# Down projection: product order of the first token block, and DMA loads and stores moved to the GpSimd queue

A Trainium2 kernel in Tile, reviewed for correctness before it was run.

## The reference

~~~python
import jax, jax.numpy as jnp
from jax import lax
import numpy as np
D_MODEL = 1024
BATCH = 1
SEQ = 2048
DEPTH = 1
DEC_BATCH = 8
DEC_SEQ = 16
PAST_LEN = 512
CHUNK = 64
M_HEADS = 4
M_HEAD_DIM = 128
M_WIDTH = M_HEADS * M_HEAD_DIM
A_Q_HEADS = 8
A_KV_HEADS = 2
A_HEAD_DIM = 64
A_GROUP = A_Q_HEADS // A_KV_HEADS
A_WIDTH = A_Q_HEADS * A_HEAD_DIM
KV_WIDTH = A_KV_HEADS * A_HEAD_DIM
MIX_WIDTH = M_WIDTH + A_WIDTH
IN_WIDTH = 4 * M_WIDTH + 2 * M_HEADS + A_WIDTH + 2 * KV_WIDTH
WINDOW = 128
WIN_CHUNKS = WINDOW // CHUNK
ROPE_THETA = 10000.0
D_FF = 2816
UP_WIDTH = 2 * D_FF
CONV_W = 3
LN_EPS = 1e-5
DEEPNORM_ALPHA = (2 * DEPTH) ** 0.25
DEEPNORM_BETA = (8 * DEPTH) ** -0.25
kernel_name = 'hybrid_mlstm_swa_convffn_stream_step'
def layer_norm(x, g, b):
    xf = x.astype(jnp.float32)
    mu = jnp.mean(xf, axis=-1, keepdims=True)
    var = jnp.mean(jnp.square(xf - mu), axis=-1, keepdims=True)
    y = (xf - mu) * lax.rsqrt(var + LN_EPS) * g.astype(jnp.float32) + b.astype(jnp.float32)
    return y.astype(x.dtype)
def head_norm(h, g):
    mu = jnp.mean(h, axis=-1, keepdims=True)
    var = jnp.mean(jnp.square(h - mu), axis=-1, keepdims=True)
    return (h - mu) * lax.rsqrt(var + LN_EPS) * g.astype(jnp.float32).reshape(M_HEADS, M_HEAD_DIM)
def rope(x, pos):
    half = x.shape[-1] // 2
    inv = ROPE_THETA ** (-jnp.arange(half, dtype=jnp.float32) / half)
    ang = pos.astype(jnp.float32)[:, None] * inv[None, :]
    cos = jnp.cos(ang)[:, None, :]
    sin = jnp.sin(ang)[:, None, :]
    xf = x.astype(jnp.float32)
    x1, x2 = xf[..., :half], xf[..., half:]
    return jnp.concatenate([x1 * cos - x2 * sin, x2 * cos + x1 * sin], axis=-1).astype(x.dtype)
def split_in(z):
    sizes = (M_WIDTH, M_WIDTH, M_WIDTH, M_WIDTH, M_HEADS, M_HEADS, A_WIDTH, KV_WIDTH, KV_WIDTH)
    idx = []
    acc = 0
    for s in sizes[:-1]:
        acc += s
        idx.append(acc)
    return jnp.split(z, idx, axis=-1)
def mlstm_chunkwise(q, k, v, logi, logf, C0, n0, m0, chunk):
    B, T, H, D = q.shape
    nc = T // chunk
    def vec_chunks(a):
        return a.astype(jnp.float32).reshape(B, nc, chunk, H, D).transpose(1, 0, 3, 2, 4)
    def gate_chunks(a):
        return a.reshape(B, nc, chunk, H).transpose(1, 0, 3, 2)
    causal = jnp.tril(jnp.ones((chunk, chunk), dtype=bool))
    def step(carry, inp):
        C, n, m = carry
        qc, kc, vc, li, lf = inp
        b = jnp.cumsum(lf, axis=-1)
        inter = b + m[..., None]
        dmat = jnp.where(causal, b[..., :, None] - b[..., None, :] + li[..., None, :], -jnp.inf)
        mt = jnp.maximum(inter, jnp.max(dmat, axis=-1))
        w_inter = jnp.exp(inter - mt)
        s = jnp.einsum('bhld,bhsd->bhls', qc, kc) * jnp.exp(dmat - mt[..., None])
        num = w_inter[..., None] * jnp.einsum('bhld,bhde->bhle', qc, C) + jnp.einsum('bhls,bhse->bhle', s, vc)
        den = w_inter * jnp.einsum('bhld,bhd->bhl', qc, n) + jnp.sum(s, axis=-1)
        h = num / jnp.maximum(jnp.abs(den), jnp.exp(-mt))[..., None]
        b_last = b[..., -1]
        g = b_last[..., None] - b + li
        m_new = jnp.maximum(b_last + m, jnp.max(g, axis=-1))
        decay = jnp.exp(b_last + m - m_new)
        wk = jnp.exp(g - m_new[..., None])
        C_new = decay[..., None, None] * C + jnp.einsum('bhl,bhld,bhle->bhde', wk, kc, vc)
        n_new = decay[..., None] * n + jnp.einsum('bhl,bhld->bhd', wk, kc)
        return (C_new, n_new, m_new), h
    carry0 = (C0.astype(jnp.float32), n0.astype(jnp.float32), m0.astype(jnp.float32))
    (C1, n1, m1), hs = lax.scan(step, carry0, (vec_chunks(q), vec_chunks(k), vec_chunks(v), gate_chunks(logi), gate_chunks(logf)))
    h = hs.transpose(1, 0, 3, 2, 4).reshape(B, T, H, D)
    return h, C1, n1, m1
def band_attend(q, k, v, mask, sinks):
    s = jnp.einsum('bnlkgd,bnskd->bnkgls', q, k, preferred_element_type=jnp.float32) * (A_HEAD_DIM ** -0.5)
    if mask is not None:
        s = jnp.where(mask, s, -jnp.inf)
    sink = sinks.astype(jnp.float32).reshape(A_KV_HEADS, A_GROUP)[None, None, :, :, None, None]
    mx = jnp.maximum(jnp.max(s, axis=-1, keepdims=True), sink)
    p = jnp.exp(s - mx)
    p = p / (jnp.sum(p, axis=-1, keepdims=True) + jnp.exp(sink - mx))
    o = jnp.einsum('bnkgls,bnskd->bnlkgd', p.astype(v.dtype), v, preferred_element_type=jnp.float32)
    return o.astype(v.dtype)
def swa_prompt(q, k, v, sinks):
    B, T = q.shape[0], q.shape[1]
    nc = T // CHUNK
    qc = q.reshape(B, nc, CHUNK, A_KV_HEADS, A_GROUP, A_HEAD_DIM)
    pad = ((0, 0), (WIN_CHUNKS * CHUNK, 0), (0, 0), (0, 0))
    kp = jnp.pad(k, pad).reshape(B, nc + WIN_CHUNKS, CHUNK, A_KV_HEADS, A_HEAD_DIM)
    vp = jnp.pad(v, pad).reshape(B, nc + WIN_CHUNKS, CHUNK, A_KV_HEADS, A_HEAD_DIM)
    kb = jnp.concatenate([kp[:, j:j + nc] for j in range(WIN_CHUNKS + 1)], axis=2)
    vb = jnp.concatenate([vp[:, j:j + nc] for j in range(WIN_CHUNKS + 1)], axis=2)
    band = (WIN_CHUNKS + 1) * CHUNK
    valid = (jnp.arange(nc)[:, None] + jnp.arange(band)[None, :] // CHUNK - WIN_CHUNKS) >= 0
    o = band_attend(qc, kb, vb, valid[None, :, None, None, None, :], sinks)
    return o.reshape(B, T, A_WIDTH)
def swa_step(q, k, v, k_cache, v_cache, sinks):
    B, T = q.shape[0], q.shape[1]
    qc = q.reshape(B, 1, T, A_KV_HEADS, A_GROUP, A_HEAD_DIM)
    kb = jnp.concatenate([k_cache.astype(k.dtype), k], axis=1)[:, None]
    vb = jnp.concatenate([v_cache.astype(v.dtype), v], axis=1)[:, None]
    o = band_attend(qc, kb, vb, None, sinks)
    return o.reshape(B, T, A_WIDTH)
def conv_ffn(h, conv_prev, w_up, w_conv, b_conv, w_down):
    T = h.shape[1]
    u = h @ w_up
    ext = jnp.concatenate([conv_prev.astype(u.dtype), u], axis=1)
    c = b_conv + sum(ext[:, j:j + T] * w_conv[j] for j in range(CONV_W))
    a, g = jnp.split(c, 2, axis=-1)
    return (jax.nn.silu(g) * a) @ w_down, ext[:, -(CONV_W - 1):]
def trunk_layer(x, pos, C0, n0, m0, k_cache, v_cache, conv_prev, mchunk,
                w_in, b_igate, b_fgate, g_mlstm_norm, attn_sinks, w_out, ln1_g, ln1_b,
                w_up, w_conv, b_conv, w_down, ln2_g, ln2_b):
    B, T, _ = x.shape
    qm, km, vm, om, ip, fp, qa, ka, va = split_in(x @ w_in)
    qm = qm.reshape(B, T, M_HEADS, M_HEAD_DIM)
    km = km.reshape(B, T, M_HEADS, M_HEAD_DIM) * (M_HEAD_DIM ** -0.5)
    vm = vm.reshape(B, T, M_HEADS, M_HEAD_DIM)
    logi = ip.astype(jnp.float32) + b_igate.astype(jnp.float32)
    logf = jax.nn.log_sigmoid(fp.astype(jnp.float32) + b_fgate.astype(jnp.float32))
    hm, C1, n1, m1 = mlstm_chunkwise(qm, km, vm, logi, logf, C0, n0, m0, mchunk)
    og = jax.nn.sigmoid(om.astype(jnp.float32)).reshape(B, T, M_HEADS, M_HEAD_DIM)
    hm = (og * head_norm(hm, g_mlstm_norm)).reshape(B, T, M_WIDTH).astype(x.dtype)
    qa = rope(qa.reshape(B, T, A_Q_HEADS, A_HEAD_DIM), pos)
    ka = rope(ka.reshape(B, T, A_KV_HEADS, A_HEAD_DIM), pos)
    va = va.reshape(B, T, A_KV_HEADS, A_HEAD_DIM)
    if k_cache is None:
        ha = swa_prompt(qa, ka, va, attn_sinks)
        k_rows, v_rows = ka[:, -WINDOW:], va[:, -WINDOW:]
    else:
        ha = swa_step(qa, ka, va, k_cache, v_cache, attn_sinks)
        k_rows, v_rows = ka, va
    mix = jnp.concatenate([hm, ha], axis=-1) @ w_out
    h = layer_norm(DEEPNORM_ALPHA * x + mix, ln1_g, ln1_b)
    f, conv_rows = conv_ffn(h, conv_prev, w_up, w_conv, b_conv, w_down)
    y = layer_norm(DEEPNORM_ALPHA * h + f, ln2_g, ln2_b)
    return y, (C1, n1, m1, k_rows, v_rows, conv_rows)
def setup_inputs(seed: int = 0) -> dict:
    key = jax.random.key(seed)
    ks = jax.random.split(key, 24)
    def nrm(k, shape, scale):
        return jax.random.normal(k, shape, jnp.float32) * scale
    return {
        'x_prompt': nrm(ks[0], (BATCH, SEQ, D_MODEL), 1.0),
        'x_sample': nrm(ks[1], (DEC_BATCH, DEC_SEQ, D_MODEL), 1.0),
        'state_mlstm_C': nrm(ks[2], (DEPTH, DEC_BATCH, M_HEADS, M_HEAD_DIM, M_HEAD_DIM), 0.3),
        'state_mlstm_n': nrm(ks[3], (DEPTH, DEC_BATCH, M_HEADS, M_HEAD_DIM), 0.3),
        'state_mlstm_m': nrm(ks[4], (DEPTH, DEC_BATCH, M_HEADS), 1.0),
        'cache_swa_k': nrm(ks[5], (DEPTH, DEC_BATCH, WINDOW, A_KV_HEADS, A_HEAD_DIM), 1.0),
        'cache_swa_v': nrm(ks[6], (DEPTH, DEC_BATCH, WINDOW, A_KV_HEADS, A_HEAD_DIM), 1.0),
        'state_conv': nrm(ks[7], (DEPTH, DEC_BATCH, CONV_W - 1, UP_WIDTH), 1.0),
        'w_in': nrm(ks[8], (DEPTH, D_MODEL, IN_WIDTH), D_MODEL ** -0.5),
        'b_igate': nrm(ks[9], (DEPTH, M_HEADS), 0.1),
        'b_fgate': jnp.linspace(3.0, 6.0, M_HEADS, dtype=jnp.float32)[None, :] + nrm(ks[10], (DEPTH, M_HEADS), 0.1),
        'g_mlstm_norm': 1.0 + nrm(ks[11], (DEPTH, M_WIDTH), 0.02),
        'attn_sinks': nrm(ks[12], (DEPTH, A_Q_HEADS), 0.5),
        'w_out': nrm(ks[13], (DEPTH, MIX_WIDTH, D_MODEL), MIX_WIDTH ** -0.5 * DEEPNORM_BETA),
        'ln1_g': 1.0 + nrm(ks[14], (DEPTH, D_MODEL), 0.02),
        'ln1_b': nrm(ks[15], (DEPTH, D_MODEL), 0.02),
        'w_up': nrm(ks[16], (DEPTH, D_MODEL, UP_WIDTH), D_MODEL ** -0.5),
        'w_conv': nrm(ks[17], (DEPTH, CONV_W, UP_WIDTH), CONV_W ** -0.5),
        'b_conv': nrm(ks[18], (DEPTH, UP_WIDTH), 0.02),
        'w_down': nrm(ks[19], (DEPTH, D_FF, D_MODEL), D_FF ** -0.5 * DEEPNORM_BETA),
        'ln2_g': 1.0 + nrm(ks[20], (DEPTH, D_MODEL), 0.02),
        'ln2_b': nrm(ks[21], (DEPTH, D_MODEL), 0.02),
    }
def reference(x_prompt, x_sample, state_mlstm_C, state_mlstm_n, state_mlstm_m, cache_swa_k, cache_swa_v,
              state_conv, w_in, b_igate, b_fgate, g_mlstm_norm, attn_sinks, w_out, ln1_g, ln1_b,
              w_up, w_conv, b_conv, w_down, ln2_g, ln2_b):
    bp, tp = x_prompt.shape[0], x_prompt.shape[1]
    bs, ts = x_sample.shape[0], x_sample.shape[1]
    pos_p = jnp.arange(tp, dtype=jnp.int32)
    pos_s = PAST_LEN + jnp.arange(ts, dtype=jnp.int32)
    hp, hs = x_prompt, x_sample
    sp, ss = [], []
    for l in range(DEPTH):
        w = (w_in[l], b_igate[l], b_fgate[l], g_mlstm_norm[l], attn_sinks[l], w_out[l], ln1_g[l], ln1_b[l],
             w_up[l], w_conv[l], b_conv[l], w_down[l], ln2_g[l], ln2_b[l])
        hp, st_p = trunk_layer(hp, pos_p,
                               jnp.zeros((bp, M_HEADS, M_HEAD_DIM, M_HEAD_DIM), jnp.float32),
                               jnp.zeros((bp, M_HEADS, M_HEAD_DIM), jnp.float32),
                               jnp.zeros((bp, M_HEADS), jnp.float32),
                               None, None,
                               jnp.zeros((bp, CONV_W - 1, UP_WIDTH), hp.dtype),
                               CHUNK, *w)
        hs, st_s = trunk_layer(hs, pos_s, state_mlstm_C[l], state_mlstm_n[l], state_mlstm_m[l],
                               cache_swa_k[l], cache_swa_v[l], state_conv[l], ts, *w)
        sp.append(st_p)
        ss.append(st_s)
    P = [jnp.stack([s[i] for s in sp]) for i in range(6)]
    S = [jnp.stack([s[i] for s in ss]) for i in range(6)]
    return (hp, hs, P[0], P[1], P[2], P[3], P[4], P[5], S[0], S[1], S[2], S[3], S[4], S[5])
_drawn_inputs = setup_inputs
def setup_inputs(seed=0):
    import zlib
    import numpy as np
    out = dict(_drawn_inputs(seed))
    spreads = {}
    factors = {'g_mlstm_norm': 21.665,
     'attn_sinks': 200.0,
     'ln1_g': 2.758,
     'ln1_b': 2.75,
     'b_conv': 6.948,
     'ln2_g': 25.864,
     'ln2_b': 24.016,
     'cache_swa_k': 6.852,
     'cache_swa_v': 5.457}
    for name, (base, spread) in spreads.items():
        noise = np.random.default_rng([zlib.crc32(name.encode()), seed]).standard_normal(out[name].shape)
        drawn = base * np.exp(spread * noise) if base else spread * noise
        out[name] = __import__('jax').numpy.asarray(drawn.astype(out[name].dtype))
    for name, factor in factors.items():
        out[name] = (out[name] * factor).astype(out[name].dtype)
    return out
~~~

## The kernel before

This version passed the check below.

Parts that the change does not touch are left out, as marked.

~~~python
from contextlib import ExitStack
import numpy as np
import concourse.bass as bass
import concourse.tile as tile
from concourse import mybir
F32 = mybir.dt.float32
F32R = mybir.dt.float32r
AF = mybir.ActivationFunctionType
ALU = mybir.AluOpType
AX = mybir.AxisListType
P = 128
D = 1024
KD = D // P
SEQ = 2048
DB = 8
DS = 16
NPT = SEQ // P
NT = NPT + 1
TOK = NT * P
MH = 4
FF = 2816
NFF = FF // P
NUP = 2 * NFF
EPS = 1e-5
ALPHA = 2.0 ** 0.25
KSCALE = float(np.float32(128.0 ** -0.5))
NEG = -1e30
RING = 3
XBUFS = 10
BLOCKS = [[16, 0, 1], [2, 3, 4, 5], [6, 7, 8, 9], [10, 11, 12, 13], [14, 15]]
FBLOCKS = [[0, 1, 2, 3, 4, 5], [6, 7, 8, 9, 10, 11], [12, 13, 14, 15, 16]]
ORDER = ((0, 6), (0, 2), (0, 5), (1, 1), (0, 3), (1, 7), (0, 4))
SUMS = (6, 5, 7, 3)
AHEAD = 6
NK2 = NFF // 2
DORDER = (1, 4, 6, 2, 5, 7, 3)
DLAST = (1, 4, 6, 2, 5, 3, 7)
DUNITS = [range(k, min(k + 2, NK2)) for k in range(0, NK2, 2)]
def _consts():
    c = {}
    c["ident"] = np.eye(P, dtype=np.float32)
    l = np.arange(P)
    c["mcau"] = np.where(l[:, None] <= l[None, :], 0.0, NEG).astype(np.float32)
    c["mblk"] = np.where((l[:, None] <= l[None, :]) & (l[:, None] // DS == l[None, :] // DS), 0.0, NEG).astype(np.float32)
    ch = l[:, None] // 64
    kc = l[None, :] // 64
    own = np.where(kc <= ch, 0.0, NEG)
    prev = np.where(kc >= ch, 0.0, NEG)
    c["mswa"] = np.stack([np.concatenate([prev, own], 1), np.concatenate([own, prev], 1)], 1).astype(np.float32)
    half = 32
    inv = (np.float32(10000.0) ** (-np.arange(half, dtype=np.float32) / np.float32(half))).astype(np.float32)
    pos = np.concatenate([np.arange(SEQ), 512 + np.tile(np.arange(DS), DB)]).astype(np.float32)
    ang = (pos[:, None] * inv[None, :]).astype(np.float32)
    rp = np.stack([np.cos(ang), np.sin(ang)], 1).astype(np.float32)
# ... lines 55 to 73 left out
def _layout(i):
# ... lines 75 to 91 left out
    a["wup"] = f("w_up")[0].reshape(KD, P, NUP, P).transpose(2, 1, 0, 3)
    a["wdn"] = f("w_down")[0].reshape(NFF, P, D)
    a["cw"] = np.concatenate([f("w_conv")[0].reshape(3, NUP, P), f("b_conv")[0].reshape(1, NUP, P)], 0).transpose(2, 1, 0)
    a["sconv"] = f("state_conv")[0].reshape(DB, 2, NUP, P).transpose(3, 2, 0, 1)
    a["kcT"] = f("cache_swa_k")[0].reshape(DB, P, P).transpose(2, 0, 1)
    a["vc"] = f("cache_swa_v")[0].reshape(DB, P, P).transpose(1, 0, 2)
    c0 = f("state_mlstm_C")[0].transpose(2, 1, 0, 3)
    n0 = f("state_mlstm_n")[0].transpose(2, 1, 0)[..., None]
    a["cn0"] = np.concatenate([c0, n0], -1)
    a["m0"] = f("state_mlstm_m")[0].T
    gb = np.concatenate([f("b_fgate")[0], f("b_igate")[0]])
# ... lines 103 to 110 left out
OUTS = {
# ... lines 112 to 115 left out
def _results(r):
    C = np.ascontiguousarray
# ... lines 118 to 158 left out
class Prog:
    def __init__(self, tc, a):
        self.tc, self.nc, self.a = tc, tc.nc, a
    def pool(self, name, bufs=1, space=None, **kw):
        if space is not None:
            kw["space"] = space
        return self.tc.tile_pool(name=name, bufs=bufs, **kw)
# ... lines 166 to 174 left out
    def run(self):
        PS = bass.MemoryType.PSUM
        nb = len(BLOCKS)
        with ExitStack() as es:
            def enter(*a, **k):
# ... lines 180 to 194 left out
            self.specs = self.w_specs()
            for b in range(nb):
                chains.weave(self.with_sums(b, self.i_block(b)))
                self.i_done = b + 1
            close(mcm)
            self.mp, mcm = enter("osb")
            self.o_setup()
            for b in range(nb - 1):
                chains.weave(self.o_block(b))
            chains.until(NPT - 1)
# ... lines 205 to 209 left out
            self.f_setup()
            dense = self.o_block(nb - 1)
            first = self.f_hT(0)
            next(first)
            n = 0
            for i, _ in enumerate(dense):
                if i >= 2:
                    next(first, None)
                if i == 16:
                    self.f_tokens(0, 1, "t1", "t3", 7, "t2", 6)
                if i >= 22 and n < AHEAD:
                    self.f_next()
                    n += 1
# ... lines 223 to 225 left out
            close(xcm)
            self.f2, f2cm = enter("f2sb")
            self.f_ups(n)
            close(f2cm)
            self.f2, f2cm = enter("dsb")
            self.f_downs()
            for cm in (f2cm, fpcm, fcm):
                close(cm)
    def setup(self):
        nc, a, cp, dp = self.nc, self.a, self.cp, self.dp
        self.ident = cp.tile([P, P], F32, name="ident")
        self.eps = cp.tile([P, 1], F32, name="eps")
        nc.vector.memset(self.eps, EPS)
        self.mhalf = cp.tile([P, 8], F32, name="mhalf")
        nc.vector.memset(self.mhalf, -0.5)
        self.zqk = [dp.tile([8, P, P * len(b)], F32, name=f"zqk{i}") for i, b in enumerate(BLOCKS)]
        self.zv = [dp.tile([P, 512], F32, name=f"zv{t}") for t in range(NT)]
        self.zog = [dp.tile([P, 512], F32, name=f"zog{t}") for t in range(NT)]
        self.zqa = [dp.tile([P, 512], F32, name=f"zqa{t}") for t in range(NT)]
        self.zkv = [dp.tile([P, 256], F32, name=f"zkv{t}") for t in range(NT)]
        self.zmix = [dp.tile([KD, P, P * len(b)], F32, name=f"zmix{i}") for i, b in enumerate(BLOCKS)]
        self.zh = [dp.tile([P, D], F32, name=f"zh{t}") for t in range(NT)]
        self.zw = [dp.tile([4, P, 1024], F32, name=f"zw{j}") for j in range(NFF)]
        self.zc = [dp.tile([P, 2, len(FBLOCKS[0]) * P], F32, name=f"zc{j}") for j in range(NFF)]
        self.zt = dp.tile([2, NK2, P, D], F32, name="zt")
        self.zf = [dp.tile([NFF, P, len(b) * P], F32, name=f"zf{i}") for i, b in enumerate(FBLOCKS)]
    def w_split(self, src, s0, s1, parts=1, pool=None):
        wp, n = self.wp, s0 * s1
        raw = wp.tile([P, 1024], F32, name="wraw", tag="wraw", bufs=4)
        if pool is None:
            hi = wp.tile([P, 1024], F32R, name="whi", tag="whi", bufs=5)
            lo = wp.tile([P, 1024], F32R, name="wlo", tag="wlo", bufs=5)
        else:
            hi = pool.tile([P, 1024], F32R, name="dhi", tag="dhi", bufs=3)
            lo = pool.tile([P, 1024], F32R, name="dlo", tag="dlo", bufs=3)
# ... lines 261 to 280 left out
    def x_slice(self, b, k):
        nc, nb = self.nc, len(BLOCKS)
        W = len(BLOCKS[b % nb]) * P
        if b == 0 and k % 2:
            raw = self.wp.tile([P, 1024], F32, name="xraw", tag="wraw", bufs=4)
        else:
            raw = self.xp.tile([P, 512], F32, name="xraw", tag="xraw", bufs=3)
        if b < nb:
            c0 = sum(len(x) for x in BLOCKS[:b]) * P
            nc.sync.dma_start(raw[:, :W], self.a["xT"][:, k, c0:c0 + W])
        else:
            if k == 0:
                for t in BLOCKS[b - nb]:
                    self.chains.until(t)
            nc.sync.dma_start(raw[:, :W], self.zmix[b - nb][k])
        h = self.xp.tile([P, 512], F32R, name="xh", tag="xh", bufs=XBUFS)
        l = self.xp.tile([P, 512], F32R, name="xl", tag="xl", bufs=XBUFS)
        nc.scalar.copy(h[:, :W], raw[:, :W])
        (nc.gpsimd if b and k % 2 else nc.vector).tensor_sub(l[:, :W], raw[:, :W], h[:, :W].bitcast(F32))
        self.xs.setdefault(b, []).append((h, l))
    def group(self, b, tiles, u0, N, last):
        xs = self.xs[b]
        un = [self.unit(u0 + u) for u in range(4)]
        rounds = [[i] for i in range(len(tiles))]
        if last:
            rounds = rounds[:-2] + [rounds[-2] + rounds[-1]]
        for r in rounds:
            ps = {i: self.dps.tile([P, 512], F32, name="dps", tag="dps") for i in r}
            for k in range(KD):
# ... lines 310 to 314 left out
                if r is rounds[-1]:
                    if k % 2:
                        self.unit(u0 + 4 + k // 2)
                    if last and b + 1 < 2 * len(BLOCKS):
                        self.x_slice(b + 1, k)
            for i in r:
                yield 0, i, ps[i]
    def i_block(self, b):
        nc = self.nc
        tiles = BLOCKS[b]
        n = len(tiles)
        W = n * P
        u0 = 24 * b
# ... lines 328 to 332 left out
        for ft in range(8):
            wh, wl = self.unit(u0 + ft)
            self.unit(u0 + ft + 2)
            if b == 0 and ft == 2:
                self.i_setup()
                self.t_setup()
            ps = self.dps.tile([P, 512], F32, name="dps", tag="dps")
# ... lines 340 to 348 left out
        self.gates[b] = ip_g = self.tp.tile([P, 4, 8], F32, name="gates", tag="gates", bufs=2)
        for g in range(4):
            for cost, ti, ps in self.group(b, tiles, u0 + 8 + 4 * g, 512 if g else 264, g == 3):
                yield cost
                if ps is None:
                    continue
                t = tiles[ti]
                if g == 0:
                    nc.scalar.copy(ip_g[:, ti, :], ps[:, :8])
# ... lines 358 to 363 left out
                    nc.scalar.copy(ev[:, :512], ps)
                    nc.sync.dma_start(self.zv[t], ev[:, :512])
                elif g == 2:
                    ev = self.zev()
                    nc.scalar.activation(ev[:, :512], ps, AF.Tanh, scale=0.5)
                    nc.vector.scalar_tensor_tensor(ev[:, :512], ev[:, :512], 1.0, self.gm, op0=ALU.add, op1=ALU.mult)
                    nc.sync.dma_start(self.zog[t], ev[:, :512])
                else:
                    self.rope(ps, 8, t, self.zqa[t])
    def with_sums(self, b, dense):
        mine = range(b * 3, min(b * 3 + 3, NK2))
        for i, cost in enumerate(dense):
            yield cost
            if i % 48 == 40 and i // 48 < len(mine):
                self.d_sums(mine[i // 48])
    def d_sums(self, k):
        nc, V = self.nc, self.nc.vector
        x, y = [self.mp.tile([P, D], F32, name=n, tag=n, bufs=1) for n in ("tx", "ty")]
        nc.sync.dma_start(x, self.a["wdn"][k])
        nc.sync.dma_start(y, self.a["wdn"][NK2 + k])
        l, r = slice(0, 512), slice(512, D)
        V.tensor_sub(x[:, l], x[:, r], x[:, l])
        V.tensor_sub(x[:, r], y[:, r], x[:, r])
        V.tensor_sub(y[:, r], y[:, r], x[:, l])
        V.tensor_sub(y[:, l], y[:, l], y[:, r])
        nc.sync.dma_start(self.zt[0, k], x)
        nc.sync.dma_start(self.zt[1, k], y)
    def rope(self, ps, nh, t, dst):
        nc, ip = self.nc, self.mp
        src = ps.rearrange("p (h s d) -> p h s d", h=nh, s=2)
        cos = self.ropet[:, t, 0:1, :].rearrange("p (a o) d -> p a o d", a=1).to_broadcast([P, nh, 2, 32])
        sin = self.ropet[:, t, 1:2, :].rearrange("p (a o) d -> p a o d", a=1).to_broadcast([P, nh, 2, 32])
        B = ip.tile([P, 512], F32, name="rb", tag="rb", bufs=1)
        A = self.zev()
        v = lambda x: x[:, :nh * 64].rearrange("p (h s d) -> p h s d", h=nh, s=2)
        nc.vector.tensor_mul(v(A), src, cos)
        nc.vector.tensor_mul(v(B), src, sin)
        nc.gpsimd.tensor_sub(v(A)[:, :, 0], v(A)[:, :, 0], v(B)[:, :, 1])
        nc.gpsimd.tensor_add(v(A)[:, :, 1], v(A)[:, :, 1], v(B)[:, :, 0])
        nc.sync.dma_start(dst, A[:, :nh * 64])
    def zev(self):
        return self.mp.tile([P, 512], F32, name="zev", tag="zev", bufs=3)
    def i_setup(self):
        nc, a, ip = self.nc, self.a, self.mp
        self.ropet = ip.tile([P, NT, 2, 32], F32, name="ropet", tag="ropet", bufs=1)
        nc.sync.dma_start(self.ropet, a["rope"])
        self.gm = ip.tile([P, 512], F32, name="gm", tag="gm", bufs=1)
        nc.sync.dma_start(self.gm, a["gm"].to_broadcast([P, 512]))
        nc.vector.tensor_scalar_mul(self.gm, self.gm, 0.5)
    def bank(self, shape, name):
        return self.tps.tile(shape, F32, name=name, tag="tb")
    def t_setup(self):
        nc, a, tp = self.nc, self.a, self.tp
        def ld(n):
            t = self.one("k_" + n, list(a[n].shape))
            nc.sync.dma_start(t, a[n])
            return t
# ... lines 421 to 435 left out
        for i in range(2):
            for l, n, src, sh in ((self.ae, "ae", oz, [100, P]), (self.me, "me", oz, [100, P]), (self.re, "re", dz, [100, MH, P])):
                t = self.one(f"{n}{i}", sh, F32R)
                nc.vector.tensor_copy(t, src)
                l.append(t)
        self.kh, self.kl = [self.one(n, [P, RING, P], F32R) for n in ("kringh", "kringl")]
        self.vv = self.one("vring", [P, RING, 2, 2, 64], F32R)
        self.C = self.work("C", [P, MH, 129], bufs=2)
        nc.vector.memset(self.C, 0.0)
        self.mc = self.one("mc0", [MH, 1])
        nc.vector.memset(self.mc, 0.0)
    def one(self, n, sh, dt=F32):
        return self.tp.tile(sh, dt, name=n, tag=n, bufs=1)
    def work(self, tag, sh, dt=F32, bufs=1, name=None):
        return self.tp.tile(sh, dt, name=name or tag, tag=tag, bufs=bufs)
    def gate_logs(self, b):
        nc, tp = self.nc, self.tp
        n = len(BLOCKS[b])
        g = tp.tile([P, 4, 8], F32, name="g1", tag="g1", bufs=2)
        nc.vector.tensor_add(g[:, :n], self.gates[b][:, :n], self.gb.rearrange("p (o m) -> p o m", o=1).to_broadcast([P, n, 8]))
        x = g[:, :n, 0:4]
        w = [tp.tile([P, 4, 4], F32, name=f"gl{i}", tag=f"gl{i}", bufs=1)[:, :n] for i in range(5)]
        e, d, s, s2, p = w
        V = nc.vector
# ... lines 460 to 483 left out
    def hilo_rhs(self, re, M):
# ... lines 485 to 488 left out
        bc = lambda r: r.rearrange("p (o m) -> p o m", o=1).to_broadcast([MH, MH, P])
        nc.gpsimd.tensor_tensor(re[0:4], bc(h.bitcast(F32)), self.delta, op=ALU.mult)
        nc.gpsimd.tensor_tensor(re[96:100], bc(l), self.delta, op=ALU.mult)
    def emt_row(self, b, M):
        y = self.row("y")
# ... lines 494 to 508 left out
    def m_chain(self):
# ... lines 510 to 513 left out
        for t in range(NPT):
# ... lines 515 to 523 left out
            pend = None
            if t + 1 < NPT and self.i_done > self.place(t + 1)[0]:
                pend = self.m_rows(t + 1, *self.place(t + 1))
            yield 300, 8000
# ... lines 528 to 531 left out
    def m_rows(self, t, b, ti):
        V = self.nc.vector
# ... lines 534 to 546 left out
    def m_load(self, t, b, ti):
# ... lines 548 to 551 left out
        nc.sync.dma_start(v1[:, :, :P], self.zv[t].rearrange("p (h e) -> p h e", h=MH))
        nc.gpsimd.memset(v1[:, :, P:129], 1.0)
        og = self.work("og", [P, MH, P])
        nc.sync.dma_start(og, self.zog[t].rearrange("p (h e) -> p h e", h=MH))
# ... lines 556 to 584 left out
    def m_norm(self, num, emt, og):
        nc = self.nc
        V = nc.vector
# ... lines 588 to 603 left out
        V.tensor_scalar_add(q, q, EPS)
        nc.gpsimd.tensor_tensor(s, q, self.mhalf[:, :MH], op=ALU.pow)
        V.tensor_mul(s, s, r)
        for h in range(MH):
# ... lines 608 to 620 left out
    def m_tile(self, t, b, ti, ae, me, re, y):
        nc = self.nc
        V = nc.vector
# ... lines 624 to 628 left out
        kt = self.m_ktok(qk)
        nc.gpsimd.tensor_mul(qk[:, 0:4], qk[:, 0:4], wi)
        kw = self.work("kw", [P, MH, P])
        V.tensor_mul(kw, kt, dt[:, :, P - 1:P].to_broadcast([P, MH, P]))
# ... lines 633 to 672 left out
    def swa(self, t):
        nc = self.nc
        V = nc.vector
# ... lines 676 to 691 left out
        N = nk * P
# ... lines 693 to 695 left out
        for kvh in range(2):
# ... lines 697 to 714 left out
            V.reciprocal(sm, sm)
            nc.gpsimd.tensor_mul(sc[:, :, :N], sc[:, :, :N], sm.rearrange("p (h o) -> p h o", o=1).to_broadcast([P, 4, N]))
            scs.append(sc)
        yield 2600, 7500
# ... lines 719 to 738 left out
    def t_sample(self):
        nc, a = self.nc, self.a
        V = nc.vector
# ... lines 742 to 753 left out
        V.tensor_tensor_scan(M, self.seg[:, 2], ar, 0.0, op0=ALU.add, op1=ALU.max)
        ms = self.one("r_ms", [MH, DB])
        V.tensor_add(ms, bc[:, DS - 1::DS], M[:, DS - 1::DS])
        nc.sync.dma_start(a["m_s"], ms)
# ... lines 758 to 776 left out
        for q in qm:
            nc.gpsimd.memset(q, 0.0)
        yield 1900, 6000
        num = []
        last = lambda w, h, b0, n: w[:, h, DS - 1::DS].rearrange("p (b o) -> p b o", o=1)[:, b0:b0 + n].to_broadcast([P, n, 129])
        for j in range(2):
            ps = self.bank([P, 2, 129], "pnum")
            for i in range(2):
# ... lines 785 to 791 left out
                for bb in range(DB):
                    nc.tensor.matmul(ps[:, i], q[:, bb * P:(bb + 1) * P], cn[:, bb], start=False, stop=bb == DB - 1)
                nc.gpsimd.tensor_mul(cn, cn, last(wi, h, 0, DB))
                for i3, b0 in enumerate((0, 3, 6)):
                    nb = min(3, DB - b0)
                    vw = self.work(("qh", "ql")[i3 % 2], [P, nb, 129], name="vws")
                    V.tensor_mul(vw, v1[:, h:h + 1, :].to_broadcast([P, nb, 129]), last(dt, h, b0, nb))
                    pc = self.bank([P, 3, 129], "pcs")
                    nc.tensor.matmul(pc[:, :nb].rearrange("p b e -> p (b e)"), ktok[:, h], vw.rearrange("p b e -> p (b e)"), start=True, stop=True)
                    V.tensor_add(cn[:, b0:b0 + nb], cn[:, b0:b0 + nb], pc[:, :nb])
                nc.sync.dma_start(a["cn_s"][:, h], cn)
                yield 4000, 3500
# ... lines 804 to 809 left out
    def swa_sample(self):
        nc, a = self.nc, self.a
        V = nc.vector
# ... lines 813 to 816 left out
        V.tensor_copy(qs.rearrange("p b (j l) -> p j b l", j=4), pq.rearrange("p j (b l) -> p j b l", b=DB))
        ks = self.work("ql", [P, P], name="ks")
        V.tensor_copy(ks, pk)
        yield 550, 3500
        mix = self.work("mixa", [P, 4, P])
        NK = P + DS
        HB = DB // 2
        sk = self.sinkx.to_broadcast([P, HB])
        for half in range(2):
# ... lines 826 to 834 left out
            for b0 in (0, 2):
                ps = self.bank([P, 2, NK], "pscs")
                for i in range(2):
                    b = half * HB + b0 + i
                    for kvh in range(2):
                        rs = slice(64 * kvh, 64 * kvh + 64)
                        nc.tensor.matmul(ps[rs, i, :P], qs[rs, b], kc[rs, b0 + i], start=True, stop=True)
                        nc.tensor.matmul(ps[rs, i, P:], qs[rs, b], ks[rs, b * DS:(b + 1) * DS], start=True, stop=True)
                V.tensor_reduce(mx[:, b0:b0 + 2], ps, axis=AX.X, op=ALU.max)
                V.tensor_copy(sc[:, b0:b0 + 2], ps)
# ... lines 845 to 851 left out
            V.reciprocal(sm, sm)
            nc.gpsimd.tensor_mul(sc, sc, sm.rearrange("p (b o) -> p b o", o=1).to_broadcast([P, HB, NK]))
            yield 2700, 6500
            pts = self.work("pth", [P, 2, HB, P], name="pts")
# ... lines 856 to 881 left out
    def stats(self, y):
        nc = self.nc
        V = nc.vector
        st = self.wp.tile([P, 2, 6], F32, name="lst", tag="lst", bufs=2)
        mv = self.wp.tile([P, 2], F32, name="lmv", tag="lmv", bufs=2)
        s = self.wp.tile([P, 2], F32, name="lsc", tag="lsc", bufs=2)
# ... lines 888 to 890 left out
        V.tensor_scalar_add(s[:, 1:2], mv[:, 1:2], EPS)
        nc.gpsimd.tensor_tensor(s[:, 0:1], s[:, 1:2], self.mhalf[:, 0:1], op=ALU.pow)
        return mv, s
    def norm(self, y, g, bb):
        nc = self.nc
        V = nc.vector
# ... lines 897 to 899 left out
        V.tensor_mul(y, y, g)
        nc.gpsimd.tensor_add(y, y, bb)
    def o_setup(self):
        self.ln1 = []
        for n in ("ln1_g", "ln1_b"):
            t = self.mp.tile([P, D], F32, name="o_" + n, tag="o_" + n)
            self.nc.sync.dma_start(t, self.a[n].to_broadcast([P, D]))
            self.ln1.append(t)
    def o_block(self, b):
        nc, nb = self.nc, len(BLOCKS)
        tiles = BLOCKS[b]
        ys = []
        for t in tiles:
            y = self.mp.tile([P, D], F32, name="ymix", tag="ymix", bufs=4)
            nc.sync.dma_start(y, self.a["x"][t])
            ys.append(y)
        for hf in range(2):
            c = slice(hf * 512, hf * 512 + 512)
            for cost, ti, ps in self.group(nb + b, tiles, 24 * nb + 8 * b + 4 * hf, 512, hf == 1):
                yield cost
                if ps is None:
                    continue
                y = ys[ti]
                nc.vector.scalar_tensor_tensor(y[:, c], y[:, c], ALPHA, ps, op0=ALU.mult, op1=ALU.add)
                if hf:
                    self.norm(y, *self.ln1)
                    nc.sync.dma_start(self.zh[tiles[ti]], y)
    def f_setup(self):
        nc, a, fp = self.nc, self.a, self.fp
        one = lambda n, sh, dt=F32: fp.tile(sh, dt, name=n, tag=n, bufs=1)
        self.cw = one("cw", [P, NUP, 4])
        nc.sync.dma_start(self.cw, a["cw"])
        nc.vector.tensor_scalar_mul(self.cw[:, :NFF], self.cw[:, :NFF], 0.5)
        self.sconv = one("sconv", [P, 2, NFF, DB, 2])
        nc.sync.dma_start(self.sconv, a["sconv"].rearrange("p (v j) b r -> p v j b r", v=2))
        self.prev = one("prev", [P, 2, NFF, 2])
        nc.vector.memset(self.prev, 0.0)
        self.convs = one("convs", [P, 2, NFF, DB, 2])
        self.hraw, self.hc, self.wr, self.wc = {}, {}, {}, {}
        self.slot, self.made = 0, 0
        nb = len(FBLOCKS)
        pairs = [(b, j) for b in range(nb) for j in range(NFF)]
        self.seq = [(0, 0, 1), (0, 0, 7)]
        for g in range(len(pairs)):
            self.seq += [(*pairs[g + d], s) for d, s in ORDER if g + d < len(pairs)]
    def f_hT(self, b):
        nc, fp = self.nc, self.fp
        self.hraw[b] = R = fp.tile([P, KD, 768], F32, name="hraw", tag="hraw", bufs=1)
        tiles = FBLOCKS[b]
        hs = {}
        tags = ["hst", "hst"] + (["hh7", "hl7", "hh6", "hl6"] if b == 0 else [])
        def load(ti):
            if ti < len(tiles):
                tag = tags[ti] if ti < len(tags) else "hst"
                hs[ti] = fp.tile([P, D], F32, name="hst", tag=tag, bufs=2 if tag == "hst" else 1)
                nc.sync.dma_start(hs[ti], self.zh[tiles[ti]])
        for ti in range(len(tags)):
            load(ti)
        yield
        for ti in range(len(tiles)):
            for i in range(2):
                ps = self.fup.tile([P, 4, P], F32, name="fht", tag="fht", bufs=2)
# ... lines 962 to 967 left out
    def f_tokens(self, b, *steps):
        V = self.nc.vector
        R, W = self.hraw[b], len(FBLOCKS[b]) * P
# ... lines 971 to 973 left out
        for s in steps:
# ... lines 975 to 982 left out
            else:
                pool = self.fp if s in (1, 7, 6) else self.f2
                hi = pool.tile([P, 4, 384], F32R, name=f"hh{s}", tag=f"hh{s}", bufs=1)
                lo = pool.tile([P, 4, 384], F32R, name=f"hl{s}", tag=f"hl{s}", bufs=1)
                self.split(hi[:, :, :h], lo[:, :, :h], src[s])
                self.hc[b, s] = hi[:, :, :h], lo[:, :, :h]
    def f_slot(self, dt=F32R):
        self.slot = (self.slot + 1) % 2
        return self.wp.tile([P, KD, P], dt, name="uw", tag=("whi", "wlo")[self.slot], bufs=5)
    def f_raw(self, b, j):
        nc = self.nc
        v, g = [self.wp.tile([P, KD, P], F32, name=n, tag="wraw", bufs=4) for n in ("wv", "wg")]
# ... lines 995 to 1000 left out
    def f_next(self):
# ... lines 1002 to 1006 left out
        if s == 1:
            if (b, j) not in self.wr:
                self.f_raw(b, j)
            if b == 0:
# ... lines 1011 to 1016 left out
                self.wr[b, j] = v, g, s12, s34
        if s == 5 and (b, j) != (len(FBLOCKS) - 1, NFF - 1):
            self.f_raw(b + (j + 1) // NFF, (j + 1) % NFF)
        w = self.f_slot().rearrange("p (i k) m -> p i k m", i=2)
        i = SUMS.index(s) if s in SUMS else None
        keep = None if i is None else self.zw[j][i].rearrange("p (i k m) -> p i k m", i=2, k=4)
        if b and i is not None:
            nc.sync.dma_start(w.bitcast(F32), keep)
        else:
# ... lines 1026 to 1033 left out
    def f_ups(self, n):
# ... lines 1035 to 1037 left out
        self.banks = [[pool.tile([P, 512], F32, name=n, tag=n) for _ in range(3)] for pool, n in ((self.dps, "dps"), (self.fup, "fup"))]
# ... lines 1039 to 1041 left out
        self.f_tokens(0, 2, 5, "t4", 3, 4)
        nb = len(FBLOCKS)
        nxt = None
        for i, (b, j, s) in enumerate(self.seq):
            if s == 6 and j == 6 and b + 1 < nb:
                nxt = self.f_hT(b + 1)
            self.f_product(b, j, s)
            while self.made < min(i + 1 + (AHEAD if b == 0 else AHEAD + 2), len(self.seq)):
                self.f_next()
            self.f_after(b, j, s)
            if nxt and s in (6, 5):
                next(nxt, None)
            if b + 1 < nb and j == NFF - 1:
                if s == 1:
                    for _ in nxt:
                        pass
                    nxt = None
                self.f_tokens(b + 1, *{1: (1, "t1", "t3"), 7: (7, "t2"), 6: (6,), 2: (2,), 5: (5, "t4"), 3: (3,), 4: (4,)}[s])
            if b == nb - 1 and j == NFF - 3 and s == 6:
                self.d_begin()
            if b == nb - 1 and j == NFF - 1 and s not in (1, 7):
                self.d_weights()
                if s != 4:
# ... lines 1065 to 1067 left out
    def f_product(self, b, j, s):
# ... lines 1069 to 1073 left out
        for k in range(4):
            for i, (l, r) in enumerate(((wh, hh), (wh, hl), (wl, hh))):
                mm(ps, l[:, k], r[:, k], start=s in (1, 7) and k == 0 and i == 0, stop=k == 3 and i == 2, skip_group_check=True)
    def f_after(self, b, j, s):
        nc, f2 = self.nc, self.f2
        V, S = nc.vector, nc.scalar
        W = len(FBLOCKS[b]) * P
        h = W // 2
        has_s = NPT in FBLOCKS[b]
        WP = W - P if has_s else W
        n = WP + (DB * (DS + 2) if has_s else 0)
        A, B, C = [x[:, :h] for x in self.banks[j % 2]]
# ... lines 1086 to 1090 left out
        if s == 6:
            u = f2.tile([P, 2, 770], F32, name="u", tag="u", bufs=1)
            self.u = u, *[f2.tile([P, 384], F32, name=m, tag=m, bufs=1)[:, :h] for m in ("u2", "u4")]
# ... lines 1094 to 1112 left out
        V.tensor_add(u[:, 1, 2:2 + h], C, u2)
        nc.gpsimd.tensor_copy(u[:, :, 0:2], self.prev[:, :, j])
        if has_s:
            nc.gpsimd.tensor_copy(us[:, :, :, 0:2], self.sconv[:, :, j])
        c = f2.tile([P, 2, 768], F32, name="cc", tag="cc", bufs=2)[:, :, :n]
        for v in range(2):
            w = [self.cw[:, v * NFF + j, i:i + 1] for i in range(4)]
            S.activation(c[:, v], u[:, v, 2:2 + n], AF.Identity, bias=w[3], scale=w[2])
            for i in (1, 0):
                V.scalar_tensor_tensor(c[:, v], u[:, v, i:i + n], w[i], c[:, v], op0=ALU.mult, op1=ALU.add)
        nc.gpsimd.tensor_copy(self.prev[:, :, j], u[:, :, WP:WP + 2])
        if has_s:
            nc.gpsimd.tensor_copy(self.convs[:, :, j], us[:, :, :, DS:])
        if b == 0:
            nc.sync.dma_start(self.zc[j], c)
# ... lines 1128 to 1131 left out
        if b and i is not None:
            W0 = len(FBLOCKS[0]) * P
            c = f2.tile([P, 2, 768], F32, name="cc", tag="cc", bufs=2)[:, :, :W0]
            nc.sync.dma_start(c, self.zc[i])
            self.f_gate(c, 0, i, W0, W0)
    def f_gate(self, c, b, j, WP, n):
        nc, V = self.nc, self.nc.vector
        W = len(FBLOCKS[b]) * P
        th = self.f2.tile([P, 768], F32, name="th", tag="th", bufs=1)[:, :n]
        nc.scalar.activation(th, c[:, 1], AF.Tanh, scale=0.5)
        V.scalar_tensor_tensor(th, th, 1.0, c[:, 1], op0=ALU.add, op1=ALU.mult)
        V.tensor_mul(c[:, 0], th, c[:, 0])
        nc.sync.dma_start(self.zf[b][j, :, :WP], c[:, 0, :WP])
        if n > WP:
            nc.sync.dma_start(self.zf[b][j, :, WP:].rearrange("p (b l) -> p b l", b=DB),
                              c[:, 0, WP:].rearrange("p (b l) -> p b l", b=DB)[:, :, 2:])
    def d_begin(self):
        nb = len(FBLOCKS)
        self.dseq = [(b, s, u) for b in range(nb) for s in (DLAST if b == nb - 1 else DORDER) for u in range(len(DUNITS))]
        self.dw, self.df, self.dr = {}, {}, {}
        self.nw = self.nt = self.ring = 0
        self.d_load(0, 1)
    def d_shape(self, b):
        n = len(FBLOCKS[b])
        return n // 2 * P, (n % 2) * P
    def d_load(self, b, q):
        h, one = self.d_shape(b)
        pool, tag = (self.fp, "hraw") if q == 1 else (self.f2, f"r{q}")
        self.dr[b, q] = r = pool.tile([P, NK2, 384], F32, name=f"r{q}", tag=tag, bufs=1)
        k0 = 0 if q in (1, 3) else NK2
        c0 = 0 if q in (1, 2) else h
        for ks in (slice(0, 6), slice(6, NK2)):
            z = self.zf[b][k0:k0 + NK2][ks].rearrange("k p m -> p k m")
            self.nc.sync.dma_start(r[:, ks, :h], z[:, :, c0:c0 + h])
            if one and q in (1, 2):
                self.nc.sync.dma_start(r[:, ks, h:h + one], z[:, :, 2 * h:])
    def d_weights(self):
        if self.nw >= len(self.dseq):
            return
        b, s, u = self.dseq[self.nw]
        self.nw += 1
        ks = DUNITS[u]
        m, k0, c0 = {1: (None, 0, 0), 2: (None, NK2, 0), 3: (None, NK2, 512), 5: (0, 0, 0), 7: (0, 0, 512), 4: (1, 0, 0), 6: (1, 0, 512)}[s]
        src = self.a["wdn"] if m is None else self.zt[m]
        src = src[k0 + ks[0]:k0 + ks[-1] + 1, :, c0:c0 + 512].rearrange("k p n -> p k n")
        self.dw[b, s, u] = self.w_split(src, len(ks), 512)
    def d_tokens(self):
        if self.nt >= len(self.dseq):
            return
        V = self.nc.vector
        b, s, u = self.dseq[self.nt]
        self.nt += 1
        h, one = self.d_shape(b)
        ks = slice(DUNITS[u][0], DUNITS[u][-1] + 1)
        n = len(DUNITS[u])
        r = {q: self.dr[b, q][:, ks, :h] for q in (1, 2, 3, 4) if (b, q) in self.dr}
        w = self.fp.tile([P, 2, 2, 384], F32R, name="fu", tag=("hh1", "hl1", "hh7", "hl7", "hh6", "hl6")[self.ring % 6], bufs=1)
        self.ring += 1
        if s == 6:
            V.tensor_sub(r[1], r[4], r[1])
        q = {1: 1, 4: 4, 6: 1, 2: 2, 5: 4, 7: 3, 3: 2}[s]
        wide = h + one if s in (1, 2, 3) else h
        self.split(w[:, 0, :n, :wide], w[:, 1, :n, :wide], self.dr[b, q][:, ks, :wide])
        if s == 5 and one:
            self.split(w[:, 0, :n, h:h + one], w[:, 1, :n, h:h + one], self.dr[b, 1][:, ks, h:h + one])
        if s == 4:
            V.tensor_add(r[4], r[3], r[4])
            V.tensor_sub(r[3], r[1], r[3])
        if s == 5:
            V.tensor_sub(r[2], r[2], r[1])
        self.df[b, s, u] = w[:, 0], w[:, 1]
        if u == len(DUNITS) - 1 and b + 1 < len(FBLOCKS):
            for q in {5: (1, 4), 7: (3,), 3: (2,)}.get(s, ()):
                self.d_load(b + 1, q)
    def f_downs(self):
        nc, a, f2 = self.nc, self.a, self.f2
        V, S = nc.vector, nc.scalar
        mm = nc.tensor.matmul
        ln2 = []
        for n in ("ln2_g", "ln2_b"):
            t = self.fp.tile([P, D], F32, name="f_" + n, tag="hst", bufs=2)
            nc.sync.dma_start(t, a[n].to_broadcast([P, D]))
            ln2.append(t)
        for q in (4, 3, 2):
            self.d_load(0, q)
        x = [self.fup.tile([P, 512], F32, name="fht", tag="fht", bufs=2) for _ in range(2)]
        banks = self.banks[0] + self.banks[1] + x
        for bank in x:
            for i in range(4):
                mm(bank[:, i * P:(i + 1) * P], self.ident, self.ident, start=i == 0, stop=i == 3, skip_group_check=True)
        role = {1: (0, 1, 2), 2: (0, 1, 2), 4: (3, 4, 5), 6: (6, 7, 3), 5: (6, 7, 3), 3: (6, 7, 3), 7: (4, 5, 0)}
        nb = len(FBLOCKS)
        ys = {}
        def add(t, half, ps, first):
            y = ys[t][:, half * 512:half * 512 + 512]
            if first:
                V.scalar_tensor_tensor(y, y, ALPHA, ps, op0=ALU.mult, op1=ALU.add)
            else:
                V.tensor_add(y, y, ps)
        def finish(t):
            if t == last_tile:
                self.norm_last(ys[t], *ln2, a["y"][t])
            else:
                self.norm(ys[t], *ln2)
                nc.sync.dma_start(a["y"][t], ys[t])
        for g, (b, s, u) in enumerate(self.dseq):
            tiles = FBLOCKS[b]
            h, one = self.d_shape(b)
            np_ = h // P
            last_tile = FBLOCKS[-1][2 * (len(FBLOCKS[-1]) // 2) - 1]
            if s == 1 and u == 0:
                for t in tiles:
                    ys[t] = f2.tile([P, D], F32, name="yacc", tag="yacc", bufs=6)
                    nc.sync.dma_start(ys[t], self.zh[t])
            wh, wl = self.dw.pop((b, s, u))
            fh, fl = self.df.pop((b, s, u))
            cols = [p for p in range(np_)] + ([np_] if one and s in (1, 2, 5, 3) else [])
            n = len(DUNITS[u])
            for p in cols:
                ps = banks[role[s][2 if p == np_ else p]]
                c = slice(p * P, p * P + P)
                for k in range(n):
                    for i, (l, r) in enumerate(((fh, wh), (fh, wl), (fl, wh))):
                        mm(ps, l[:, k, c], r[:, k], start=s in (1, 4, 7) and u == 0 and k == 0 and i == 0,
                           stop=u == len(DUNITS) - 1 and k == n - 1 and i == 2, skip_group_check=True)
            if u == len(DUNITS) - 1:
                for p in cols:
                    ps = banks[role[s][2 if p == np_ else p]]
                    if p == np_:
                        t = tiles[2 * np_]
                        if s in (2, 3):
                            add(t, s == 3, ps, True)
                            if s == 3:
                                finish(t)
                        continue
                    ta, tb = tiles[p], tiles[np_ + p]
                    if s == 1:
                        if p < 2:
# ... lines 1270 to 1272 left out
                    elif s == 4:
                        add(tb, 0, ps, True)
                        if p == 0 and (one or np_ == 3):
                            S.copy(banks[role[6][2]], banks[role[1][2]])
                    elif s == 6:
# ... lines 1278 to 1284 left out
                    elif s == 3:
                        add(ta, 1, ps, True)
                        finish(ta)
            while self.nw < min(g + 5, len(self.dseq)):
                self.d_weights()
            while self.nt < min(g + 6, len(self.dseq)):
                self.d_tokens()
def kernel(**inputs):
# ... lines 1293 to 1296 left out
    args = {n: nc.dram_tensor(n, v.shape, F32, kind="ExternalInput").ap() for n, v in arrays.items()}
    for n, s in OUTS.items():
        args[n] = nc.dram_tensor(n, s, F32, kind="ExternalOutput").ap()
# ... lines 1300 to 1304 left out
~~~

## The change

The change shortens the start of the down projection. In the first token block the second product now runs directly after the first. It needs only the `r2` tokens and plain `w_down` weights, so the `r4` and `r3` loads get more time to land. The bulk DMAs of `d_sums`, `d_load`, the `yacc` reloads and the `y` stores move from the sync queue to the GpSimd queue, so that they do not hold up the weight stream. The `yacc` loads are also spread over the units of product 1, one tile per unit.

~~~diff
--- before.py
+++ after.py
@@ -32,8 +32,9 @@
 ORDER = ((0, 6), (0, 2), (0, 5), (1, 1), (0, 3), (1, 7), (0, 4))
 SUMS = (6, 5, 7, 3)
 AHEAD = 6
 NK2 = NFF // 2
+DFIRST = (1, 2, 4, 6, 5, 7, 3)
 DORDER = (1, 4, 6, 2, 5, 7, 3)
 DLAST = (1, 4, 6, 2, 5, 3, 7)
 DUNITS = [range(k, min(k + 2, NK2)) for k in range(0, NK2, 2)]
 def _consts():
@@ -378,17 +379,17 @@
                 self.d_sums(mine[i // 48])
     def d_sums(self, k):
         nc, V = self.nc, self.nc.vector
         x, y = [self.mp.tile([P, D], F32, name=n, tag=n, bufs=1) for n in ("tx", "ty")]
-        nc.sync.dma_start(x, self.a["wdn"][k])
-        nc.sync.dma_start(y, self.a["wdn"][NK2 + k])
+        nc.gpsimd.dma_start(x, self.a["wdn"][k])
+        nc.gpsimd.dma_start(y, self.a["wdn"][NK2 + k])
         l, r = slice(0, 512), slice(512, D)
         V.tensor_sub(x[:, l], x[:, r], x[:, l])
         V.tensor_sub(x[:, r], y[:, r], x[:, r])
         V.tensor_sub(y[:, r], y[:, r], x[:, l])
         V.tensor_sub(y[:, l], y[:, l], y[:, r])
-        nc.sync.dma_start(self.zt[0, k], x)
-        nc.sync.dma_start(self.zt[1, k], y)
+        nc.gpsimd.dma_start(self.zt[0, k], x)
+        nc.gpsimd.dma_start(self.zt[1, k], y)
     def rope(self, ps, nh, t, dst):
         nc, ip = self.nc, self.mp
         src = ps.rearrange("p (h s d) -> p h s d", h=nh, s=2)
         cos = self.ropet[:, t, 0:1, :].rearrange("p (a o) d -> p a o d", a=1).to_broadcast([P, nh, 2, 32])
@@ -1146,9 +1147,9 @@
             nc.sync.dma_start(self.zf[b][j, :, WP:].rearrange("p (b l) -> p b l", b=DB),
                               c[:, 0, WP:].rearrange("p (b l) -> p b l", b=DB)[:, :, 2:])
     def d_begin(self):
         nb = len(FBLOCKS)
-        self.dseq = [(b, s, u) for b in range(nb) for s in (DLAST if b == nb - 1 else DORDER) for u in range(len(DUNITS))]
+        self.dseq = [(b, s, u) for b in range(nb) for s in (DFIRST, *[DORDER] * (nb - 2), DLAST)[b] for u in range(len(DUNITS))]
         self.dw, self.df, self.dr = {}, {}, {}
         self.nw = self.nt = self.ring = 0
         self.d_load(0, 1)
     def d_shape(self, b):
@@ -1161,11 +1162,11 @@
         k0 = 0 if q in (1, 3) else NK2
         c0 = 0 if q in (1, 2) else h
         for ks in (slice(0, 6), slice(6, NK2)):
             z = self.zf[b][k0:k0 + NK2][ks].rearrange("k p m -> p k m")
-            self.nc.sync.dma_start(r[:, ks, :h], z[:, :, c0:c0 + h])
+            self.nc.gpsimd.dma_start(r[:, ks, :h], z[:, :, c0:c0 + h])
             if one and q in (1, 2):
-                self.nc.sync.dma_start(r[:, ks, h:h + one], z[:, :, 2 * h:])
+                self.nc.gpsimd.dma_start(r[:, ks, h:h + one], z[:, :, 2 * h:])
     def d_weights(self):
         if self.nw >= len(self.dseq):
             return
         b, s, u = self.dseq[self.nw]
@@ -1211,9 +1212,9 @@
         for n in ("ln2_g", "ln2_b"):
             t = self.fp.tile([P, D], F32, name="f_" + n, tag="hst", bufs=2)
             nc.sync.dma_start(t, a[n].to_broadcast([P, D]))
             ln2.append(t)
-        for q in (4, 3, 2):
+        for q in (2, 4, 3):
             self.d_load(0, q)
         x = [self.fup.tile([P, 512], F32, name="fht", tag="fht", bufs=2) for _ in range(2)]
         banks = self.banks[0] + self.banks[1] + x
         for bank in x:
@@ -1232,18 +1233,18 @@
             if t == last_tile:
                 self.norm_last(ys[t], *ln2, a["y"][t])
             else:
                 self.norm(ys[t], *ln2)
-                nc.sync.dma_start(a["y"][t], ys[t])
+                nc.gpsimd.dma_start(a["y"][t], ys[t])
         for g, (b, s, u) in enumerate(self.dseq):
             tiles = FBLOCKS[b]
             h, one = self.d_shape(b)
             np_ = h // P
             last_tile = FBLOCKS[-1][2 * (len(FBLOCKS[-1]) // 2) - 1]
-            if s == 1 and u == 0:
-                for t in tiles:
-                    ys[t] = f2.tile([P, D], F32, name="yacc", tag="yacc", bufs=6)
-                    nc.sync.dma_start(ys[t], self.zh[t])
+            if s == 1 and u < len(tiles):
+                t = tiles[u]
+                ys[t] = f2.tile([P, D], F32, name="yacc", tag="yacc", bufs=6)
+                nc.gpsimd.dma_start(ys[t], self.zh[t])
             wh, wl = self.dw.pop((b, s, u))
             fh, fl = self.df.pop((b, s, u))
             cols = [p for p in range(np_)] + ([np_] if one and s in (1, 2, 5, 3) else [])
             n = len(DUNITS[u])
~~~

## The check

The check is the build for the chip, then a run in the instruction-level simulator with its race detector on. The run must end, and the outputs must be finite and agree with the reference within bounds. The ways it can end:

A. it passes
B. a data race: two accesses to the same memory (SBUF, PSUM or DRAM) that nothing orders, a PSUM bank conflict among them
C. a semaphore race: a wait that different increments can meet, or an increment or clear that is not ordered with a wait and can change what the wait sees
D. deadlock or hang: instructions wait on each other for ever, whether the build finds the cycle, the simulator stops, or the run times out
E. NaN or inf turns up in an output or on the way
F. wrong values: finite, but they differ from the reference by more than the check allows
G. a read of memory that was never written or still holds another tile's data, or an access out of bounds
H. the build refuses the kernel: no space, an operand or instruction that the hardware rules do not allow, or a check of the builder such as low-precision accumulation
I. the chip stops the program with an error

## The review, before the run

The arithmetic is a seven-product Winograd scheme. From `d_sums` and `d_tokens`, with A the tokens and B the weights: P1 = A11·B11, P2 = A12·B21, P6 = S2·T2. The left half of `ta` is P1+P2. The other three output quarters start from U = P1+P6.

**Token side under DFIRST (safe).** Product 2 splits `r[2]`. Its only in-place update is `V.tensor_sub(r[2], r[2], r[1])` under `s == 5`, which still comes later. Products 4, 6, 5, 7, 3 keep their relative order, so S1, S2, S3 and S4 are formed as before. The reloads for block 1 hang on s = 5, 7 and 3, which are the last uses of those tiles.

**Prefetch (safe).** Five `d_weights` calls run before `f_downs`. Early `d_tokens` can only be product 1 units: four calls run before `f_downs`, and product 1 has six units. Product 2 tokens are first made inside `f_downs`, after `d_load(0, 2)`. The new load order 2, 4, 3 uses separate tags, so no slot order changes.

**`yacc` (safe).** `NK2` = 11 gives six units, and blocks have 6, 6 and 5 tiles, so `u < len(tiles)` covers every tile. The first use of `ys` comes after the last unit of product 1. Six slots suffice because each block finishes before the next one starts.

**DMA queue moves (safe).** The transfers neither cast nor touch PSUM. `zt`, `zf` and `zh` are pool tiles, so the dependencies between sync and GpSimd queues get generated waits. The `tx`/`ty` reload waits for the earlier stores, which come first in program order. No cycle appears.

**PSUM banks (least trust).** `role` gives products 1 and 2 banks (0, 1, 2), product 4 banks (3, 4, 5), and product 6 banks (6, 7, 3). Only products 1, 4 and 7 set `start`. Product 2 therefore adds onto P1 in place, as the Trainium skill's page "PSUM — Partial Sum Buffer" describes for a matmul without the first flag.

P1 must be saved for U before product 2 overwrites it:

- The visible guard `if p < 2:` under `s == 1` fits saving columns 0 and 1 into banks 6 and 7 at once. Those two survive the new order.
- Column 2 has no free bank until product 4 has been drained from bank 3. It is saved under `s == 4`: `if p == 0 and (one or np_ == 3): S.copy(banks[role[6][2]], banks[role[1][2]])`, which copies bank 2 to bank 3.

Block 0 has six tiles, so `h` = 384, `np_` = 3 and `one` = 0, and the condition is true. With `DORDER` = (1, 4, 6, 2, …) bank 2 still holds P1 at that copy. With `DFIRST` = (1, 2, 4, 6, …) all six units of product 2 have already accumulated into bank 2. The copy puts P1+P2 into bank 3, and products 6, 5 and 3 build on it.

For p = 2 the pair is `ta` = tile 2 and `tb` = tile 5. The right half of tile 2 and both halves of tile 5 carry an extra P2. The left half of tile 2 is still right before the norm.

P2 is a partial product over half of the 2816 contraction, the same order as the FFN term itself. The final layer norm spreads it over the row and applies a gain near 26, so rounding bounds cannot hide it. Prompt tokens 256–383 and 640–767 come out wrong. Blocks 1 and 2 keep product 4 before product 2 and stay correct.

**Would something else fire first?** Every access to banks 2 and 3 is ordered through tracked tiles, so the race detector has nothing to report. The copied data are finite and written. Bank 3's written bits are set by product 4, so later accumulation proceeds normally. Nothing is refused at build: shapes and pools are unchanged.

Chances: A 3%, B 2%, C 1%, D 2%, E 0.5%, F 90%, G 0.5%, H 0.5%, I 0.5%.

Forecast: F.

## The result

The version gave wrong values.

~~~text
output 0 (1, 2048, 1024): relative error 1.411e-01 (under 2e-2 is asked for); farthest at (0, 316, 823): 45.52411651611328 for -14.069367408752441
output 1 (8, 16, 1024): relative error 5.389e-06 (under 2e-2 is asked for); farthest at (4, 12, 639): 23.147415161132812 for 23.148303985595703
output 2 (1, 1, 4, 128, 128): relative error 3.263e-06 (under 2e-2 is asked for); farthest at (0, 0, 3, 91, 41): 0.8676167726516724 for 0.8676220178604126
output 3 (1, 1, 4, 128): relative error 3.219e-06 (under 2e-2 is asked for); farthest at (0, 0, 3, 82): -0.3270443379878998 for -0.3270473778247833
output 4 (1, 1, 4): relative error 1.452e-06 (under 2e-2 is asked for); farthest at (0, 0, 0): 0.4918336868286133 for 0.4918297529220581
output 5 (1, 1, 128, 2, 64): relative error 2.239e-05 (under 2e-2 is asked for); farthest at (0, 0, 107, 1, 1): 1.5105650424957275 for 1.5101771354675293
output 6 (1, 1, 128, 2, 64): relative error 3.234e-07 (under 2e-2 is asked for); farthest at (0, 0, 58, 0, 45): -0.46511340141296387 for -0.46511510014533997
output 7 (1, 1, 2, 5632): relative error 2.779e-06 (under 2e-2 is asked for); farthest at (0, 0, 0, 1125): -5.315855979919434 for -5.31582498550415
output 8 (1, 8, 4, 128, 128): relative error 2.556e-06 (under 2e-2 is asked for); farthest at (0, 6, 0, 106, 22): 0.630537211894989 for 0.6305431127548218
output 9 (1, 8, 4, 128): relative error 2.476e-06 (under 2e-2 is asked for); farthest at (0, 3, 3, 14): -0.3453833758831024 for -0.3453863859176636
output 10 (1, 8, 4): relative error 3.153e-07 (under 2e-2 is asked for); farthest at (0, 3, 3): 2.3307747840881348 for 2.33077335357666
output 11 (1, 8, 16, 2, 64): relative error 5.729e-06 (under 2e-2 is asked for); farthest at (0, 4, 6, 0, 1): -0.3420768976211548 for -0.3419759273529053
output 12 (1, 8, 16, 2, 64): relative error 3.246e-07 (under 2e-2 is asked for); farthest at (0, 0, 0, 0, 30): 2.598113775253296 for 2.5981154441833496
output 13 (1, 8, 2, 5632): relative error 4.438e-06 (under 2e-2 is asked for); farthest at (0, 1, 0, 1818): -2.297339677810669 for -2.2974061965942383
~~~

## Why

The cause is the product order given to token block 0. `DFIRST = (1, 2, 4, 6, 5, 7, 3)` runs product 2 before product 4. A saved copy of product 1 is taken during product 4.

The `role` table puts products 1 and 2 in the same banks, (0, 1, 2). The matmul sets `start=s in (1, 4, 7) and ...`, so product 2 adds onto product 1 in place. The other three output quarters need U = P1 + P6, which builds up in banks (6, 7, 3). Each column of P1 must therefore be copied out before product 2 adds to that column.

Columns 0 and 1 pass under the guard `if p < 2:` in the `s == 1` branch. Its body is left out, but the guard fits a copy into banks 6 and 7. Column 2 cannot be copied into bank 3 that early, because product 4's column 0 starts afresh there. It is copied later, after product 4's column 0 is drained:

`if p == 0 and (one or np_ == 3): S.copy(banks[role[6][2]], banks[role[1][2]])`

Block 0 has six tiles, so `np_` = 3, `one` = 0 and the condition holds. Under `DORDER` bank 2 holds P1 at that moment. Under `DFIRST` all six units of product 2 have already been added, so bank 3 receives P1 + P2. Products 6, 5 and 3 then accumulate on the wrong base.

Column 2 pairs tiles 2 and 5. By the algebra of the scheme, an extra P2 enters the right half of tile 2 and both halves of tile 5; the branches that drain products 6, 5 and 7 are left out of the listing. The final layer norm then changes the rest of tile 2's rows too.

The message agrees. The farthest element is token 316, feature 823. Tile 2 covers tokens 256 to 383, and features 512 to 1023 are the right half. Only output 0 fails. Output 1 is the sample tile 16, in the last block, which uses `DLAST` with product 4 before product 2. The other outputs do not depend on the down projection.

No repair is shown. The smallest one is to restore the old `self.dseq` line, so that block 0 uses `DORDER` (not run). It cures the fault rather than hiding it, because the copy again reads P1 alone.

With this bank table, keeping `DFIRST` needs column 2 of P1 stored before product 2's first matmul on that column, in a place product 4 does not overwrite. Moving the copy into bank 3 earlier would not do, since product 4 restarts that bank.

The moves to `nc.gpsimd.dma_start`, the load order `(2, 4, 3)` and the spread `yacc` loads do not alter this arithmetic. No run separates them from the order change. The run names only the farthest element, so errors in tile 5, and the absence of errors elsewhere in output 0, follow from the code and are not shown by the message.

## On a chip

Yes: the copy and the matmuls would run in the same wrong order on a chip and give finite wrong outputs without an error. This rests on the code and on the Trainium skill's page "PSUM — Partial Sum Buffer", by which a matmul without the first flag adds onto the partial sum already there where the written bits are set, as product 1 leaves them here.

## The review in hindsight

The review found the fault and chose the right letter. The deciding step was to ask when each column of P1 is saved relative to product 2: "Column 2 has no free bank until product 4 has been drained from bank 3." With `np_` = 3 for block 0, that led straight to the copy of bank 2 into bank 3 after product 2 had been added.

The predicted range, prompt tokens 256–383, contains the reported token 316, and feature 823 lies in the half named as directly wrong. Its statement that blocks 1 and 2 stay correct fits the clean output 1, which comes from block 2.

Its statement about tokens 640–767 follows from the printed code and the algebra of the scheme, but the message neither confirms nor denies it.

## What to carry to other kernels

When products that share accumulator banks are reordered, list for each bank what it holds at every copy or drain, column by column, under the new order. A copy tied to one step may depend on a later step not having begun, and the spare column that is saved late is the one to check first. Correct synchronisation does not help here: the run reported no race, only finite wrong values.
